# A change to a kernel

A Trainium2 kernel in Tile. Each change is traced through the code before it is run; then its result is given, and at the end why.

## The reference

~~~python
import jax, jax.numpy as jnp
from jax import lax
import numpy as np
D_MODEL = 1024
BATCH = 1
SEQ = 1024
DEPTH = 2
N_A_LAYERS = DEPTH // 2
N_B_LAYERS = DEPTH - N_A_LAYERS
CONV_WIDTH = 31
CONV_CH = D_MODEL
HEAD_DIM = 64
HEADS_PER_GROUP = D_MODEL // HEAD_DIM
ATTN_WIDTH = HEADS_PER_GROUP * HEAD_DIM
DILATED_GROUPS = ((128, 1), (512, 4), (2048, 16))
N_GROUPS = len(DILATED_GROUPS)
Q_WIDTH = N_GROUPS * ATTN_WIDTH
BLOCK = 128
ALIBI_MAX_EXP = 8.0
ALPHA = (2.0 * DEPTH) ** 0.25
BETA = (8.0 * DEPTH) ** -0.25
LN_EPS = 1e-5
kernel_name = "yoco_conformer_conv_dilated_attn_deepnorm"
def layer_norm(x, g, b):
    xf = x.astype(jnp.float32)
    mu = jnp.mean(xf, axis=-1, keepdims=True)
    xc = xf - mu
    var = jnp.mean(xc * xc, axis=-1, keepdims=True)
    y = xc * lax.rsqrt(var + LN_EPS) * g.astype(jnp.float32) + b.astype(jnp.float32)
    return y.astype(x.dtype)
def alibi_slopes(n_heads):
    h = jnp.arange(1, n_heads + 1, dtype=jnp.float32)
    return jnp.exp2(-ALIBI_MAX_EXP * h / n_heads)
def conformer_conv_branch(x, w_in, b_in, w_dw, b_dw, ln_g, ln_b, w_out, b_out):
    h = x @ w_in + b_in
    a, a_gate, z = jnp.split(h, 3, axis=-1)
    u = a * jax.nn.sigmoid(a_gate)
    u = lax.conv_general_dilated(
        u, w_dw[:, None, :].astype(u.dtype), window_strides=(1,),
        padding=((CONV_WIDTH - 1, 0),),
        dimension_numbers=('NWC', 'WIO', 'NWC'),
        feature_group_count=CONV_CH) + b_dw
    u = jax.nn.silu(layer_norm(u, ln_g, ln_b))
    return (u * jax.nn.silu(z)) @ w_out + b_out
def dilated_window_attention(q, k, v, slopes, window, dilation):
    B, S, H, hd = q.shape
    n_back = window // dilation
    span = dilation * BLOCK
    s_pad = -(-S // span) * span
    L = s_pad // dilation
    nb = L // BLOCK
    pad = ((0, 0), (0, s_pad - S), (0, 0), (0, 0))
    def to_blocks(t):
        t = jnp.pad(t.astype(jnp.float32), pad).reshape(B, L, dilation, H, hd)
        return t.transpose(0, 2, 1, 3, 4).reshape(B, dilation, nb, BLOCK, H, hd)
    def with_prev(t):
        prev = jnp.pad(t[:, :, :-1], ((0, 0), (0, 0), (1, 0), (0, 0), (0, 0), (0, 0)))
        return jnp.concatenate([prev, t], axis=3)
    qb = to_blocks(q)
    kk = with_prev(to_blocks(k))
    vv = with_prev(to_blocks(v))
    scores = jnp.einsum('brnqhd,brnkhd->brnhqk', qb, kk) * (hd ** -0.5)
    qi = jnp.arange(BLOCK)[:, None]
    kj = jnp.arange(2 * BLOCK)[None, :]
    dist = qi + BLOCK - kj
    band = (dist >= 0) & (dist <= n_back)
    first = (jnp.arange(nb) == 0)[:, None, None]
    valid = band[None] & ~(first & (kj < BLOCK)[None])
    bias = -slopes[:, None, None] * (dilation * dist).astype(jnp.float32)[None]
    scores = jnp.where(valid[None, None, :, None], scores + bias, -jnp.inf)
    m = jnp.max(scores, axis=-1, keepdims=True)
    p = jnp.exp(scores - m)
    denom = jnp.sum(p, axis=-1, keepdims=True)
    o = jnp.einsum('brnhqk,brnkhd->brnqhd', p / denom, vv)
    lse = (m + jnp.log(denom))[..., 0]
    o = o.reshape(B, dilation, L, H, hd).transpose(0, 2, 1, 3, 4).reshape(B, s_pad, H, hd)[:, :S]
    lse = lse.transpose(0, 1, 2, 4, 3).reshape(B, dilation, L, H).transpose(0, 2, 1, 3)
    lse = lse.reshape(B, s_pad, H)[:, :S]
    return o, lse
def dilated_attention_branch(x, w_in, w_out, b_out, k_shared, v_shared):
    B, S, _ = x.shape
    h = x @ w_in
    q = h[..., :Q_WIDTH].reshape(B, S, N_GROUPS, HEADS_PER_GROUP, HEAD_DIM)
    z = h[..., Q_WIDTH:]
    slopes = alibi_slopes(HEADS_PER_GROUP)
    outs, lses = [], []
    for g, (window, dilation) in enumerate(DILATED_GROUPS):
        o, l = dilated_window_attention(q[:, :, g], k_shared[:, :, g], v_shared[:, :, g],
                                        slopes, window, dilation)
        outs.append(o)
        lses.append(l)
    wts = jax.nn.softmax(jnp.stack(lses, axis=0), axis=0)
    o = jnp.sum(wts[..., None] * jnp.stack(outs, axis=0), axis=0)
    o = o.reshape(B, S, ATTN_WIDTH).astype(x.dtype)
    return (o * jax.nn.silu(z)) @ w_out + b_out
def setup_inputs(seed: int = 0) -> dict:
    key = jax.random.key(seed)
    ks = jax.random.split(key, 16)
    f32 = jnp.float32
    nrm = lambda k, shape: jax.random.normal(k, shape, dtype=f32)
    C, D = CONV_CH, D_MODEL
    return {
        "x": nrm(ks[0], (BATCH, SEQ, D)),
        "a_w_in": nrm(ks[1], (N_A_LAYERS, D, 3 * C)) * D ** -0.5,
        "a_b_in": 0.02 * nrm(ks[2], (N_A_LAYERS, 3 * C)),
        "a_w_dw": nrm(ks[3], (N_A_LAYERS, CONV_WIDTH, C)) * CONV_WIDTH ** -0.5,
        "a_b_dw": 0.02 * nrm(ks[4], (N_A_LAYERS, C)),
        "a_ln_g": 1.0 + 0.02 * nrm(ks[5], (N_A_LAYERS, C)),
        "a_ln_b": 0.02 * nrm(ks[6], (N_A_LAYERS, C)),
        "a_w_out": nrm(ks[7], (N_A_LAYERS, C, D)) * (C ** -0.5 * BETA),
        "a_b_out": 0.02 * nrm(ks[8], (N_A_LAYERS, D)),
        "kv_w": nrm(ks[9], (D, 2 * Q_WIDTH)) * D ** -0.5,
        "b_w_in": nrm(ks[10], (N_B_LAYERS, D, Q_WIDTH + ATTN_WIDTH)) * D ** -0.5,
        "b_w_out": nrm(ks[11], (N_B_LAYERS, ATTN_WIDTH, D)) * (ATTN_WIDTH ** -0.5 * BETA),
        "b_b_out": 0.02 * nrm(ks[12], (N_B_LAYERS, D)),
        "post_ln_g": 1.0 + 0.02 * nrm(ks[13], (DEPTH, D)),
        "post_ln_b": 0.02 * nrm(ks[14], (DEPTH, D)),
    }
def reference(x, a_w_in, a_b_in, a_w_dw, a_b_dw, a_ln_g, a_ln_b, a_w_out, a_b_out,
              kv_w, b_w_in, b_w_out, b_b_out, post_ln_g, post_ln_b):
    B, S, _ = x.shape
    k_shared = v_shared = None
    for layer in range(DEPTH):
        if layer < N_A_LAYERS:
            i = layer
            y = conformer_conv_branch(x, a_w_in[i], a_b_in[i], a_w_dw[i], a_b_dw[i],
                                      a_ln_g[i], a_ln_b[i], a_w_out[i], a_b_out[i])
        else:
            if layer == N_A_LAYERS:
                kv = (x @ kv_w).reshape(B, S, 2, N_GROUPS, HEADS_PER_GROUP, HEAD_DIM)
                k_shared, v_shared = kv[:, :, 0], kv[:, :, 1]
            i = layer - N_A_LAYERS
            y = dilated_attention_branch(x, b_w_in[i], b_w_out[i], b_b_out[i], k_shared, v_shared)
        x = layer_norm(ALPHA * x + y, post_ln_g[layer], post_ln_b[layer])
    return x
_drawn_inputs = setup_inputs
def setup_inputs(seed=0):
    import zlib
    import numpy as np
    out = dict(_drawn_inputs(seed))
    spreads = {}
    factors = {'a_b_in': 8.0,
     'a_b_dw': 8.0,
     'a_ln_g': 8.0,
     'a_ln_b': 8.0,
     'a_b_out': 4.204,
     'b_b_out': 4.089}
    for name, (base, spread) in spreads.items():
        noise = np.random.default_rng([zlib.crc32(name.encode()), seed]).standard_normal(out[name].shape)
        drawn = base * np.exp(spread * noise) if base else spread * noise
        out[name] = __import__('jax').numpy.asarray(drawn.astype(out[name].dtype))
    for name, factor in factors.items():
        out[name] = (out[name] * factor).astype(out[name].dtype)
    return out
~~~

## The kernel

This version passes the check below. Parts that the changes do not touch are left out, as marked.

~~~python
import heapq
from contextlib import ExitStack
import numpy as np
import concourse.bass as bass
import concourse.tile as tile
from concourse import mybir
from concourse._compat import with_exitstack
F32 = mybir.dt.float32
F32R = mybir.dt.float32r
AF = mybir.ActivationFunctionType
OP = mybir.AluOpType
P = 128
D = 1024
T = 1024
KT = D // P
TAPS = 31
HEADS = 16
PAIRS = HEADS // 2
HD = 64
# ... lines 20 to 23 left out
PAD = 32
N_POOL = [1, 11, 4, 15, 1, 14, 14, 15, 8, 8, 8, 6, 7, 17, 12, 22]
# ... lines 26 to 38 left out
class Box:
    pass
class Step:
    def __init__(self, eng, cost, fn, prio, table, take):
        self.eng, self.cost, self.fn, self.prio, self.table, self.take = eng, cost, fn, prio, table, take
        self.waits, self.then, self.users, self.frees = 0, [], 0, []
class Order:
    def __init__(self, bufs):
        self.bufs, self.steps = bufs, []
    def add(self, eng, cost, fn, prio, after=(), take=None, frees=(), table=None):
        step = Step(eng, cost, fn, prio, table, take)
        for o in after:
            step.waits += 1
            o.then.append(step)
        for o in frees:
            self.free(step, o)
        self.steps.append(step)
        return step
    def free(self, step, held):
        step.frees.append(held)
        held.users += 1
    def run(self):
        heaps, free_at, events, live = {}, {}, [], dict.fromkeys(self.bufs, 0)
        table, now, order = None, 0.0, []
        for i, step in enumerate(self.steps):
            step.key = (step.prio, i)
            heap = heaps.setdefault(step.eng, [])
            free_at[step.eng] = 0.0
            if not step.waits:
                heapq.heappush(heap, (step.key, step))
        while True:
            for eng, heap in heaps.items():
# ... lines 71 to 73 left out
                while heap:
                    key, step = heapq.heappop(heap)
                    if step.take and live[step.take] >= self.bufs[step.take]:
                        skipped.append((key, step))
# ... lines 78 to 80 left out
                    cost = step.cost
                    if step.table and step.table != table:
                        cost, table = cost + 1.3, step.table
                    step.start = now
                    free_at[eng] = now + cost
                    order.append(step)
                    for i, other in enumerate({o.eng: None for o in step.then}):
                        heapq.heappush(events, (now + cost + LATENCY[eng, other], len(order), i, other, step))
                    if step.frees:
                        heapq.heappush(events, (now + cost + (2.0 if eng == "dma" else RELEASE), len(order), -1, None, step))
# ... lines 91 to 97 left out
            while events and events[0][0] <= now:
                _, _, _, other, step = heapq.heappop(events)
                for o in step.frees if other is None else ():
# ... lines 101 to 103 left out
                for o in step.then:
                    if o.eng == other:
                        o.waits -= 1
                        if not o.waits:
                            heapq.heappush(heaps[other], (o.key, o))
        assert len(order) == len(self.steps), "no order"
        self.end = now
        return order
@with_exitstack
def block_kernel(ctx: ExitStack, tc: tile.TileContext, x, xT, a_w_in, a_vec, a_w_out, rows,
                 w_k, w_q, w_z, w_v1, w_v23, b_w_out, cst, dist, out, dbg=None):
    nc = tc.nc
    consts = ctx.enter_context(tc.tile_pool(name="consts", bufs=1))
    xpool = ctx.enter_context(tc.tile_pool(name="xpool", bufs=4))
    wpool = ctx.enter_context(tc.tile_pool(name="wpool", bufs=2))
    big = ctx.enter_context(tc.tile_pool(name="big", bufs=5))
    temp = ctx.enter_context(tc.tile_pool(name="temp", bufs=2))
    small = ctx.enter_context(tc.tile_pool(name="small", bufs=2))
    half = ctx.enter_context(tc.tile_pool(name="half", bufs=40))
    psum = ctx.enter_context(tc.tile_pool(name="psum", bufs=1, space=bass.MemoryType.PSUM))
    dram = ctx.enter_context(tc.tile_pool(name="dram", bufs=1, space=bass.MemoryType.DRAM))
    x1_d = dram.tile([T, D], F32, name="x1_d")
    rd_d = dram.tile([PAIRS, 2 * T], F32, name="rd_d")
    o_d = [dram.tile([PAIRS, P, T], F32, name=f"o_d{i}") for i in range(2)]
    order = Order(dict(raw=2, whi=2, wlo=2, pj=4, av=2, cv=2, b4=5, tb0=2, tb1=2, hp=40, xt=4, bias=2))
    def on(eng, cost, prio, after=(), **kw):
        return lambda fn: order.add(eng, cost, fn, prio, after, **kw)
    def slot(tag, after=()):
        return order.add("none", 0.0, lambda: None, (0,), after, take=tag)
    def load(dst, src):
        return nc.sync.dma_start(dst, src)
    def f32(ap):
        return ap.bitcast(F32)
    def hp(name, dt=F32):
        return half.tile([P, 512], dt, name=name, tag="hp")
    def tp(name, i, dt=F32):
        return temp.tile([P, 512], dt, name=name, tag=f"tb{i}")
    def b4(name, dt=F32):
        return big.tile([P, 1024], dt, name=name, tag="b4")
    def bank(name, tag, bufs=2):
        return psum.tile([P, 512], F32, name=name, tag=tag, bufs=bufs)
    def pj(name):
        return bank(name, "pj", 4)
    def xtile(name, dt=F32R):
        return xpool.tile([P, KT, 512], dt, name=name, tag="xt")
    cs = consts.tile([P, 2, P], F32, name="cs")
    ident, ones = cs[:, 0, :], cs[:, 1, :]
    av = consts.tile([P, 3 * KT + KT * TAPS + 3 * KT], F32, name="av")
    b_in = av[:, 0:24]
    w_dw = av[:, 24:24 + 248].rearrange("p (c s) -> p c s", s=TAPS)
    b_dw = av[:, 272:280]
    ln_g = av[:, 280:288]
    ln_b = av[:, 288:296]
    eps = consts.tile([P, 1], F32, name="eps")
    dst = consts.tile([P, GROUPS, 256], F32, name="dst")
    order.add("dve", 0.05, lambda: nc.vector.memset(eps, EPS), (0, 0))
    vec_in = order.add("dma", 0.4, lambda: load(av, a_vec), (1, 0.9))
    cst_in = order.add("dma", 0.4, lambda: load(cs, cst), (1, 1.9))
    dst_in = order.add("dma", 1.1, lambda: load(dst, dist), (1, 30))
    count = dict(weight=0, temp=0, unit=0)
    def step_no(what):
        count[what] += 1
        return count[what] - 1
    class Weight:
        def __init__(self, src, shape, pieces=1, hi_eng="act", spare=False):
            n = step_no("weight")
# ... lines 170 to 173 left out
            for i in range(pieces):
                self.piece(n, src, shape, i, pieces, hi_eng, hi_cost, lo_eng, lo_cost)
        def piece(self, n, src, shape, i, pieces, hi_eng, hi_cost, lo_eng, lo_cost):
            s = slice(i * shape[0] // pieces, (i + 1) * shape[0] // pieces)
            last = i == pieces - 1
            @on("dma", 1.46 / pieces, (1, n) if pieces == 1 else (1, 0.5, 2 * i + 0.5), take=None if i else "raw")
            def fetch():
                if i == 0:
                    self.raw = wpool.tile([P] + shape, F32, name="wraw", tag="raw")
                load(self.raw[:, s], src[:, s])
            self.first = self.first if i else fetch
            @on(hi_eng, hi_cost, (0.5, n), [fetch], take=None if i else "b4" if self.spare else "whi")
            def hi():
                if i == 0:
                    self.hi = self.part("whi", shape)
                if hi_eng == "act":
                    nc.scalar.activation(self.hi[:, s], self.raw[:, s], AF.Copy)
                else:
                    nc.gpsimd.tensor_scalar(self.hi[:, s], self.raw[:, s], 1.0, None, op0=OP.mult)
            @on(lo_eng, lo_cost, (0.5, n), [hi], take=None if i else "b4" if self.spare else "wlo", frees=[self.first] if last else [])
            def lo():
                if i == 0:
                    self.lo = self.part("wlo", shape)
                eng = nc.gpsimd if lo_eng == "pool" else nc.vector
                eng.tensor_sub(self.lo[:, s], self.raw[:, s], f32(self.hi[:, s]))
            self.steps.append([hi, lo])
        def part(self, name, shape):
            if self.spare:
                return b4(name, F32R).rearrange("p (k n) -> p k n", n=shape[1])
            return wpool.tile([P] + shape, F32R, name=name, tag=name)
# ... lines 204 to 208 left out
    class Bank:
        first = last = t = None
# ... lines 211 to 215 left out
    def project(name, w, src, h, prio):
        b = Bank()
        def part(k):
            @on("pe", 0.648, prio + (k,), ([b.last] if k else []) + w.ready(k, KT) + src.steps[h][k],
                take=None if k else "pj", frees=w.slots + src.slots[h] if k == KT - 1 else [])
            def mm():
                if k == 0:
                    b.t = pj(name)
                for i, (u, v) in enumerate(((w.hi, src.hi), (w.hi, src.lo), (w.lo, src.hi))):
                    nc.tensor.matmul(b.t, lhsT=u[:, k, :], rhs=v[h][:, k, :],
                                     start=k == 0 and i == 0, stop=k == KT - 1 and i == 2)
            b.first, b.last = b.first or mm, mm
# ... lines 228 to 231 left out
    def load_x(h, k):
        o = Box()
# ... lines 234 to 238 left out
        def hi():
            if k == 0:
                X.hi[h], X.lo[h] = xtile("xh"), xtile("xl")
            nc.scalar.activation(X.hi[h][:, k, :], o.t, AF.Copy)
# ... lines 243 to 245 left out
        X.steps[h].append([hi, lo])
    a_first = Weight(a_w_in[0], COLS, pieces=FIRST)
    for h in range(2):
        X.slots[h] = [slot("xt"), slot("xt")]
        for k in range(KT):
            load_x(h, k)
    U, Y, Z = {}, {}, {}
    def glu(c, h, pa, pg):
        u, s = U[c], slice(PAD + h * 512, PAD + (h + 1) * 512)
        @on("act", 0.57, (0, 1), [pg.last, u.pad, vec_in], frees=[pg.first], table="sigmoid")
        def sig():
            nc.scalar.activation(u.t[:, s], pg.t, AF.Sigmoid, bias=b_in[:, 8 + c:9 + c])
        @on("dve", 0.66, (0, 1), [sig, pa.last], frees=[pa.first])
        def mul():
            nc.vector.scalar_tensor_tensor(u.t[:, s], pa.t, b_in[:, c:c + 1], u.t[:, s], op0=OP.add, op1=OP.mult)
        u.half.append(mul)
    def unit_a(c):
        n = step_no("unit")
        wa = Weight(a_w_in[c], COLS) if c else a_first
        wg = Weight(a_w_in[8 + c], COLS)
        u = U[c] = Box()
        u.half = []
        @on("dve", 0.07, (0, 0, n), take="b4")
        def pad():
            u.t = big.tile([P, PAD + T], F32, name="u", tag="b4")
            nc.vector.memset(u.t[:, 0:PAD], 0.0)
        u.pad = pad
# ... lines 273 to 275 left out
            glu(c, h, pa[h], pg[h])
    def unit_z(c):
        n = step_no("unit")
        w = Weight(a_w_in[16 + c], COLS)
        for h in range(2):
            half_z(c, h, project("pz", w, X, h, (1, n, h)))
    def half_z(c, h, pz):
        z = Z[c, h] = Box()
        @on("act", 0.57, (0, 1), [pz.last, vec_in], take="hp", frees=[pz.first], table="silu")
        def silu():
            z.t = hp("z")
            nc.scalar.activation(z.t, pz.t, AF.Silu, bias=b_in[:, 16 + c:17 + c])
        z.step = silu
    for what in PE_ORDER:
        (unit_a if what[0] == "a" else unit_z)(int(what[1]))
    mean, var = [Bank(), Bank()], [Bank(), Bank()]
    def conv(c, h, n_pool, merged, idx):
        u, y, o, w = U[c], Box(), Box(), w_dw[:, c, :]
        Y[c, h] = y
        lone = (c, h) == (KT - 1, 1)
        def tap(s):
            f = PAD + 512 * h - s
            return u.t[:, f:f + 512], w[:, TAPS - 1 - s:TAPS - s]
        @on("act", 0.61, (1, idx), u.half[:h + 1], take="hp")
        def begin():
            y.t = hp("y")
            src, wc = tap(0)
            nc.scalar.activation(y.t, src, AF.Identity, bias=b_dw[:, c:c + 1], scale=wc)
        y.first = y.last = begin
        def pool_tap(s):
            i, q = step_no("temp") % 2, Box()
            @on("act", 0.61, (1, idx, s), u.half[:h + 1], take=f"tb{i}")
            def product():
                src, wc = tap(s)
                q.t = tp("cvt", i)
                nc.scalar.activation(q.t, src, AF.Copy, scale=wc)
            @on("pool", 1.22, (1, idx, s), [product, y.last], frees=[product])
            def plus():
                nc.gpsimd.tensor_add(y.t, y.t, q.t)
            y.last = plus
        def dve_tap(s, last):
            @on("dve", 0.67, (1, idx, s), [last] if last else u.half[:h + 1],
                take="cv" if s == n_pool and not lone else None)
            def step():
                src, wc = tap(s)
                if s == n_pool:
                    o.t = y.t if lone else bank("cva", "cv")
                if s == n_pool and merged:
                    nc.vector.tensor_scalar(o.t, src, wc, None, op0=OP.mult)
                else:
                    nc.vector.scalar_tensor_tensor(y.t if s == TAPS - 1 and not merged else o.t, src, wc,
                                                   y.t if s == n_pool else o.t, op0=OP.mult, op1=OP.add)
            return step
        for s in range(1, n_pool):
            pool_tap(s)
        first = last = None if merged else y.last
        for s in range(n_pool, TAPS):
            last = dve_tap(s, last)
            if s == n_pool:
                first = last
        if merged:
            last = order.add("dve", 0.62, lambda: nc.vector.tensor_add(y.t, y.t, o.t), (1, idx, TAPS), [last, y.last])
        for held in [u.pad] if lone else [first, u.pad]:
            order.free(last, held)
        b = mean[h]
        @on("pe", 0.86, (0, 0), [last, cst_in] + ([b.last] if b.first else []), take=None if b.first else "av")
        def mm(start=b.first is None, stop=len([1 for k in Y if k[1] == h]) == KT):
            if start:
                b.t = bank("mp", "av")
            nc.tensor.matmul(b.t, lhsT=ones, rhs=y.t, start=start, stop=stop)
        b.first, b.last = b.first or mm, mm
    def stats(h, idx):
        b = var[h]
        def square(c):
            y, q, i = Y[c, h], Box(), step_no("temp") % 2
            @on("dve", 0.6, (1, idx), [mean[h].last], frees=[mean[h].first])
            def center():
                nc.vector.tensor_sub(y.t, y.t, mean[h].t)
            @on("act", 0.52, (0, 2), [center], take=f"tb{i}")
            def sq():
                q.t = tp("sq", i)
                nc.scalar.activation(q.t, y.t, AF.Square)
            q.first = q.last = sq
            return q
        def join(q, q2):
            @on("pool", 1.22, (0, 2), [q.last, q2.last], frees=[q2.first])
            def plus():
                nc.gpsimd.tensor_add(q.t, q.t, q2.t)
            q.last = plus
        def total(q, end):
            @on("pe", 0.86, (0, 1), [q.last] + ([b.last] if b.first else []), take=None if b.first else "cv", frees=[q.first])
            def mm(start=b.first is None):
                if start:
                    b.t = bank("vp", "cv")
                nc.tensor.matmul(b.t, lhsT=ones, rhs=q.t, start=start, stop=end)
            b.first, b.last = b.first or mm, mm
        held = None
        for c in range(KT):
            q = square(c)
            if c < SUMS[h] and held is None:
                held = q
                continue
            if held:
                join(held, q)
                q, held = held, None
            total(q, c == KT - 1)
        @on("act", 0.55, (0, 2), [b.last], table="sqrt")
        def root():
# ... lines 384 to 390 stand in the diff
        y, z, g, b = Y[c, h], Z[c, h], Box(), var[h]
# ... lines 392 to 398 stand in the diff
        def mul():
            nc.gpsimd.tensor_mul(y.t, y.t, z.t)
        @on("act", 0.52, (0, 2), [mul], take="hp")
        def hi():
            g.hi = hp("uh", F32R)
            nc.scalar.activation(g.hi, y.t, AF.Copy)
        @on("dve", 0.6, (0.5, c), [hi], take="hp", frees=[y.first])
        def lo():
            g.lo = hp("ul", F32R)
            nc.vector.tensor_sub(g.lo, y.t, f32(g.hi))
        g.steps = g.slots = [hi, lo]
        UA[c, h] = g
    for idx, group in enumerate(DVE_ORDER):
        for i in range(0, len(group), 2):
            what, n = group[i], int(group[i + 1])
            if what in "cd":
                conv(n, int(what == "d"), N_POOL[len(Y)], MERGED[len(Y)], idx)
            elif what == "s":
                stats(n, idx)
            else:
                for c in range(KT):
                    apply(c, n, idx)
    class Rows:
        def __init__(self, layer, tag, after):
            self.t, self.step, self.slots = {}, {}, []
            width = 512 if tag == "hp" else 1024
            for n in range(3):
                for o in range(0, D, width):
                    self.row(layer, n, o, width, tag, after)
        def row(self, layer, n, o, width, tag, after):
            @on("dma", 0.73 * width / 512, (0, 1), after, take=tag)
            def fetch():
                t = hp("row") if tag == "hp" else b4("row")
# ... lines 432 to 436 left out
            self.slots.append(fetch)
            if n == 0:
                @on("dve", 0.34 * width / 512, (0, 3), [fetch])
                def scale():
                    for i in range(width // 512):
                        t = self.t[n, o // 512 + i]
                        nc.vector.tensor_scalar(t, t, 1.0 / ALPHA, None, op0=OP.mult)
                step = scale
            for i in range(width // 512):
                self.step[n, o // 512 + i] = step
    class Out:
        def __init__(self, h, row, src, prio):
            self.h, self.row, self.src, self.prio = h, row, src, prio
            self.r, self.ready, self.held, self.stat = {}, {}, {}, {}
            self.st = [Box() for _ in range(4)]
            self.scaled = set()
        def fetch(self, xsrc, j, ch, tile_of, after, take):
            row, h = self.row, self.h
            @on("dma", 0.73, (0, 2), after, take=take)
# ... lines 456 to 459 left out
            def plus():
                nc.gpsimd.tensor_add(self.r[j, ch], self.r[j, ch], row.t[0, ch])
            self.ready[j, ch] = plus
            self.held[j, ch] = [get] if take else after
        def product(self, ch, kps, weight_of, banks, jk=False, end=False):
            ws = {kp: weight_of(ch, kp) for kp in kps}
            todo = [(kp, j) for kp in kps for j in range(4)]
            if jk:
                cut = len(kps) - 2
                todo = todo[:4 * cut] + [(kp, j) for j in range(4) for kp in kps[cut:]]
            n = step_no("unit")
            for i, (kp, j) in enumerate(todo):
                self.part(ch, kp, j, ws[kp], banks[j], kp == kps[0], kp == kps[-1], n, i, end)
        def part(self, ch, kp, j, w, b, start, stop, n, i, end):
            src, h = self.src, self.h
            ks = (2 * kp, 2 * kp + 1)
            @on("pe", 1.296, self.prio + (n, i), w.ready() + [s for k in ks for s in src[k, h].steps] +
                ([] if start else [b.last]), take=b.tag if start else None,
                frees=w.slots + ([s for k in ks for s in src[k, h].slots] if end else []))
            def mm():
                if start:
                    b.t = bank("po", b.tag, 4 if b.tag == "pj" else 2)
                for k in ks:
                    uh, ul = (v[:, j * P:(j + 1) * P] for v in (src[k, h].hi, src[k, h].lo))
                    for m, (u, v) in enumerate(((uh, w.hi), (ul, w.hi), (uh, w.lo))):
                        nc.tensor.matmul(b.t, lhsT=u, rhs=v[:, k % 2, :],
                                         start=start and k == ks[0] and m == 0, stop=stop and k == ks[1] and m == 2)
            b.first, b.last = mm if start else b.first, mm
# ... lines 488 to 490 left out
        def evac(self, j, ch, b, final):
# ... lines 492 to 494 left out
            def add():
                r = self.r[j, ch]
                if scaled:
                    nc.vector.tensor_add(r, r, b.t)
                else:
                    nc.vector.scalar_tensor_tensor(r, r, ALPHA, b.t, op0=OP.mult, op1=OP.add)
# ... lines 501 to 508 left out
        def norm(self, j, dst_d, turned=None, paths={}):
# ... lines 510 to 515 left out
            def root():
# ... lines 517 to 525 left out
        def finish(self, j, ch, shift, dst_d, turned, path):
# ... lines 527 to 536 left out
            def bias():
# ... lines 538 to 550 left out
    def turn_x1(h, j, ch, r, ready):
# ... lines 552 to 559 left out
        def view(t):
            return t[h][:, 4 * ch:4 * ch + 4, j * P:(j + 1) * P]
# ... lines 562 to 599 left out
        return Weight(src, shape, hi_eng="pool")
# ... lines 601 to 637 left out
    def keep_q(o, g, h, b):
        s = slice(h * 512, (h + 1) * 512)
        def keep(i, own, other):
            def views():
                hi, lo, src = o.qs[i][own, s], o.qs[i][other, s], b.t[own]
                if g == 0:
                    hi, lo = (v.rearrange("p (j r i) -> p j r i", r=4, i=32) for v in (hi, lo))
                    src = src.rearrange("p (j i r) -> p j r i", r=4, i=32)
                return hi, lo, src
            @on("act", 0.48, (5, 1), [b.last], take=None if h else "b4")
            def high():
                if h == 0:
                    o.qs[i] = b4(f"qs{i}", F32R)
                hi, lo, src = views()
                nc.scalar.activation(hi, src, AF.Copy)
            @on("dve", 0.6, (5, 1), [high], frees=[b.first])
            def low():
                hi, lo, src = views()
                nc.vector.tensor_sub(lo, src, f32(hi))
# ... lines 657 to 661 left out
    def score(ps, o, i, q, k):
        r = slice(64 * i, 64 * i + 64)
        nc.tensor.matmul(ps, lhsT=q(o.qs[i]), rhs=k(o.kd[i]), start=True, stop=False)
        nc.tensor.matmul(ps, lhsT=q(o.qs[i])[r], rhs=k(o.kl)[r], start=False, stop=True)
    def reduce_in(s, ps, bias, acc):
        nc.vector.tensor_tensor_reduce(s, ps, bias, op0=OP.add, op1=OP.max, scale=1.0, scalar=NEG,
                                       accum_out=acc)
    def bias_of(a, g, i):
        o = Box()
        @on("pool", 1.03, (5, 0), [dst_in], take="bias")
        def make():
            o.t = small.tile([P, 256], F32, name="bias")
            nc.gpsimd.tensor_scalar(o.t, dst[:, g, :], slope(2 * a.p + i), None, op0=OP.mult)
        o.step = make
        return o
    def scores1(a, o, gate):
        m1 = Box()
        def part(i, m, bias):
            b = Bank()
            span = {j: (256 * (j % 2) + (0 if j else P), 256 * (j % 2) + 256) for j in (2 * m, 2 * m + 1)}
            h = m // 2
            @on("pe", 0.44, (2.8, a.p, 1), sum((o.k_steps[v] for v in range(h + 1)), o.q_steps[h] + gate),
                take="cv", frees=[o.k_slots[i], o.q_slots[i], o.kl_slot])
            def mm():
                b.t = bank("ps", "cv")
                for j, (f, e) in span.items():
                    score(b.t[:, f:e], o, i, lambda t: t[:, j * P:(j + 1) * P],
                          lambda t: t[:, max(j - 1, 0) * P:(j + 1) * P])
            @on("dve", 0.7, (5, 0), [mm, bias.step], take="hp", frees=[mm, bias.step])
            def best():
                sb = a.s1[i, m] = hp("s1")
                if "m1" not in a.__dict__:
                    a.m1 = small.tile([P, 2, 8], F32, name="m1")
                for j, (f, e) in span.items():
                    reduce_in(sb[:, f:e], b.t[:, f:e], bias.t[:, 256 - (e - f):], a.m1[:, i, j:j + 1])
            a.s1_slot[i, m] = best
            a.scored.append(best)
        for i in range(2):
            bias = bias_of(a, 0, i)
            for m in range(4):
                part(i, m, bias)
    def scores23(a, g, o, gate):
        def part(i, key, cost, dcost, todo, bias, cut, name, h):
            b = Bank()
            @on("pe", cost, (2.8, a.p, 1 + g), sum((o.k_steps[v] for v in range(h + 1)), o.q_steps[h] + gate),
                take="cv", frees=[o.k_slots[i], o.q_slots[i], o.kl_slot])
            def mm():
                b.t = bank("ps", "cv")
                for c, q, k, n, r in todo:
                    score(b.t[:, c], o, i, lambda t: t[:, q], lambda t: t[:, k])
            @on("dve", dcost, (5, 0), [mm, bias.step], take="hp", frees=[mm, bias.step])
            def best():
                if "m23" not in a.__dict__:
                    a.m23 = small.tile([P, 2, 2, 2, 4], F32, name="m23")
                a.s[name] = hp("s2")
                for c, q, k, n, r in todo:
                    reduce_in(a.s[name][:, c], b.t[:, c], bias.t[:, cut:], a.m23[:, g - 1, i, n, r:r + 1])
            a.s_slot[name] = best
            a.scored.append(best)
        for i in range(2):
            bias = bias_of(a, g, i)
            part(i, None, 0.86, 0.83, [(slice(r * P, (r + 1) * P), slice(r, 512, 4), slice(r, 512, 4), 0, r)
                                       for r in range(4)], bias, P, (i, g, 0), 0)
            for rr in range(2):
                part(i, None, 0.44, 0.7, [(slice((r % 2) * 256, (r % 2) * 256 + 256), slice(512 + r, T, 4), slice(r, T, 4), 1, r)
                                          for r in (2 * rr, 2 * rr + 1)], bias, 0, (i, g, 1 + rr), 1)
    def swap(dst_t, src_t):
        for u in range(4):
            for v in range(4):
                nc.vector.tensor_copy(dst_t[32 * u:32 * u + 32, :, :, v], src_t[32 * v:32 * v + 32, :, :, u])
    def soft(a):
        @on("dve", 1.25, (5, 0), a.scored)
        def first():
            a.mx = small.tile([P, 2, 2, 4], F32, name="mx")
            nc.vector.tensor_max(a.mx, a.m23[:, 0], a.m23[:, 1])
            a.my = small.tile([P, 2, 2, 4], F32, name="my")
            swap(a.my, a.mx)
        @on("dve", 1.35, (5, 0), [first])
        def second():
            a.nm = small.tile([P, 2, 2, 4], F32, name="nmx")
            nc.vector.tensor_max(a.nm, a.my, a.m1.rearrange("p i (n a) -> p i n a", a=4))
            nc.vector.tensor_scalar(a.nm, a.nm, -SCALE, None, op0=OP.mult)
# ... lines 744 to 747 left out
        def exp1(i, m):
            @on("act", 0.98, (6, a.p, i, 0), [second], table="exp")
            def step():
                for j in (2 * m, 2 * m + 1):
                    s = a.s1[i, m][:, 256 * (j % 2) + (0 if j else P):256 * (j % 2) + 256]
                    k = (slice(None), i, j // 4, slice(j % 4, j % 4 + 1))
                    nc.scalar.activation(s, s, AF.Exp, scale=SCALE, bias=a.nm[k], accum_out=a.d1[k])
            a.e1[i, m] = step
        def exp23(i, r, g):
            @on("act", 0.88, (6, a.p, i, 1), [second], table="exp")
            def step():
                for n, s in ((0, a.s[i, g, 0][:, r * P:(r + 1) * P]),
                             (1, a.s[i, g, 1 + r // 2][:, (r % 2) * 256:(r % 2) * 256 + 256])):
                    nc.scalar.activation(s, s, AF.Exp, scale=SCALE, bias=a.nm2[:, i, n, r:r + 1],
                                         accum_out=a.d23[:, g - 1, i, n, r:r + 1])
            a.e23[i, r, g] = step
        for i in range(2):
            for m in range(4):
                exp1(i, m)
            for rr in range(2):
                for g in (1, 2):
                    for r in (2 * rr, 2 * rr + 1):
                        exp23(i, r, g)
        @on("dve", 1.6, (5, 0), list(a.e1.values()) + list(a.e23.values()))
        def recip():
# ... lines 773 to 778 left out
            nc.vector.reciprocal(a.rd, dy)
        o = Box()
        @on("pe", 0.11, (2.8, a.p, 5), [recip], take="cv")
        def flip():
            o.t = bank("rdt", "cv")
# ... lines 784 to 792 left out
    def vals(srcs, cols, gate, n, end=False):
# ... lines 794 to 796 left out
        def part(t, kh, i):
            b = pv[t // 2]
            done = kh == 1 and t in (3, 7)
            @on("pe", 1.31, n + (i,), ws[kh].ready() + [s for k in range(4 * kh, 4 * kh + 4) for s in X1.steps[t // 4][k]] +
                ([b.last] if b.last else []), take=None if b.first else "pj",
                frees=ws[kh].slots + (X1.slots[t // 4] if done else []))
            def mm(first=b.first is None):
                if first:
                    b.t = pj("pv")
                o = b.t[:, (t % 2) * 256:(t % 2) * 256 + 256]
                for kk in range(4):
                    k = 4 * kh + kk
                    for m, (u, w) in enumerate(((X1.hi, ws[kh].hi), (X1.lo, ws[kh].hi), (X1.hi, ws[kh].lo))):
                        nc.tensor.matmul(o, lhsT=cols(u, t, k), rhs=w[:, kk, :],
                                         start=k == 0 and m == 0 and t % 2 == 0,
                                         stop=k == KT - 1 and m == 2 and t % 2 == 1, skip_group_check=True)
            b.first, b.last = b.first or mm, mm
        def keep(t):
            b, v = pv[t // 2], vs[t]
            def views():
                src = b.t[:, (t % 2) * 256:(t % 2) * 256 + 256].rearrange("p (a d) -> p a d", d=HD)
                return v.t[:, :, 0:HD], v.t[:, :, HD:], src
            @on("act", 0.27, (5, 1), [b.last] + gate, take="hp")
            def high():
                v.t = hp("v", F32R).rearrange("p (a d) -> p a d", d=P)
                hi, lo, src = views()
                nc.scalar.activation(hi, src, AF.Copy)
            @on("dve", 0.34, (5, 1), [high], frees=[b.first])
            def low():
                hi, lo, src = views()
                nc.vector.tensor_sub(lo, src, f32(hi))
            v.slot, v.step = high, low
        if end:
            todo = [(t, kh) for half_t in range(2) for kh in range(2) for t in range(4 * half_t, 4 * half_t + 4)]
        else:
            todo = [(t, kh) for kh in range(2) for t in range(8)]
# ... lines 833 to 842 left out
    def gate_z(a, gate):
        w = weight_b(w_z[a.p], COLS)
        n = fill()
        def keep(h, b):
            @on("act", 0.48, (5, 1), [b.last] + gate, take="hp", frees=[b.first], table="silu")
            def silu():
# ... lines 849 to 877 left out
    def attend1(a, i):
# ... lines 879 to 882 left out
        def part(m, prev):
# ... lines 884 to 920 left out
    def attend23(a, i):
        o1, bs = a.o1[i], {}
        def part(rr, g, r, prev):
# ... lines 924 to 946 left out
        def merge(rr, n, b, use):
            @on("dve", 0.34, (5, 0), [use, o1[n].step], frees=[b.first])
            def plus():
                o = o1[n].t.rearrange("p (m r i) -> p r m i", r=4, i=32)[:, 2 * rr:2 * rr + 2]
                nc.vector.tensor_add(o, o, b.t.rearrange("p (r n m i) -> p r n m i", n=2, m=4, i=32)[:, :, n])
# ... lines 952 to 968 left out
        for rr in range(2):
# ... lines 970 to 975 left out
    def finish(a, n):
        q, last = Box(), a.p == PAIRS - 1
# ... lines 978 to 983 left out
        def scale():
# ... lines 985 to 1018 left out
        a.p, a.s1, a.s, a.s1_slot, a.s_slot, a.o1 = p, {}, {}, {}, {}, {}
        a.scored, a.e1, a.e23, a.flip, a.done1, a.done23, a.turned = [], {}, {}, [], {}, {0: [], 1: []}, {}
        a.sz, a.sz_step, a.op, a.op_slot, a.finished, a.stored = {}, {}, {}, {}, [], []
        last = p == PAIRS - 1
# ... lines 1023 to 1049 left out
    for h in range(2):
        def fetch_u(h=h):
            def part(i):
                @on("dma", 5.1, (0.5, h, i), stored + ub[h].slots)
                def get():
                    if i == 0:
                        ub[h].t = [xtile("uhb"), xtile("ulb")]
                        for k in range(KT):
                            UB[k, h].hi, UB[k, h].lo = (t[:, k, :] for t in ub[h].t)
                    load(f32(ub[h].t[i][:, 0:PAIRS - 1, :]),
                         o_d[i][0:PAIRS - 1, :, h * 512:(h + 1) * 512].rearrange("k p t -> p k t"))
                return get
# ... lines 1062 to 1113 left out
        for step in steps:
# ... lines 1115 to 1151 left out
def kernel(**inputs):
# ... lines 1153 to 1156 left out
    for name, a in layout(**{n: np.asarray(v) for n, v in inputs.items()}).items():
        arrays[f"in_{name}_dram"] = a
        args.append(nc.dram_tensor(f"in_{name}_dram", a.shape, mybir.dt.from_np(a.dtype),
                                   kind="ExternalInput").ap())
    args.append(nc.dram_tensor("out_0_dram", (T, D), F32, kind="ExternalOutput").ap())
# ... lines 1162 to 1165 left out
~~~

## The check

Each version is built for the chip and then run in the instruction-level simulator with its race detector on. The run must end, and the outputs must be finite and agree with the reference within bounds. A version can fail by a data race, a semaphore race, a deadlock, NaN or inf, wrong values, a read of memory that it has not written, or a refusal by the build. The simulator fills memory that was never written with NaN and refuses most reads of bytes that still belong to an earlier tile. Tile gives a tile its slot at its first write; tiles of one tag take their slots in the order in which the code first writes them, while other ready work may be reordered; a deadlock over slots is found when the kernel is built.

## Change 1, to the kernel above

~~~diff
--- before.py
+++ after.py
@@ -384,7 +384,7 @@
             nc.scalar.activation(b.t, b.t, AF.Sqrt, bias=eps)
         @on("dve", 0.6, (0.5, 0), [root])
         def inverse():
-            nc.vector.reciprocal(b.t, b.t)
+            nc.vector.tensor_copy(b.t, b.t)
         b.last = inverse
     UA = {}
     def apply(c, h, idx):
@@ -392,7 +392,7 @@
         @on("dve", 0.6, (1, idx, c), [b.last], frees=[b.first])
         def norm():
             nc.vector.tensor_mul(y.t, y.t, b.t)
-        @on("act", 0.6, (0, 2), [norm], table="silu")
+        @on("act", 0.71, (0, 2), [norm], table="silu")
         def swish():
             nc.scalar.activation(y.t, y.t, AF.Silu, bias=ln_b[:, c:c + 1], scale=ln_g[:, c:c + 1])
         @on("pool", 1.2, (0, c), [swish, z.step], frees=[z.step])
~~~

### Trace

1. The diff, hunk by hunk.
   - Hunk 1, in `inverse()` of `stats(h, idx)`: `nc.vector.reciprocal(b.t, b.t)` becomes `nc.vector.tensor_copy(b.t, b.t)`. Same engine, same PSUM tile of tag "cv" (`bank("vp", "cv")`, [128, 512] fp32, one 2 KiB bank), same step and dependencies.
   - Hunk 2, in `apply(c, h, idx)`: the model cost of the "act" step `swish` goes from 0.6 to 0.71. No operand, buffer or index changes; only `Order.run` reads this number.

2. What does `b.t` hold when `inverse` runs? `total` accumulates `nc.tensor.matmul(b.t, lhsT=ones, rhs=q.t, start=start, stop=end)` over the squares of the centered y. Then `root` does `nc.scalar.activation(b.t, b.t, AF.Sqrt, bias=eps)`. The content of `ones` comes from the input `cst`, whose layout is not printed. The mean matmul uses the same `ones` and its result is subtracted directly in `center`, so the matrix must carry 1/1024. Hence b.t = sqrt(var + eps), a standard deviation per token, repeated on all partitions.

3. Is the copy legal? Input and output are one fp32 PSUM tile with identical access patterns. The Trainium skill's PSUM page allows VectorE to read and write PSUM with 4-byte dtypes, and limits it to one PSUM tensor input; the copy has one. An exact in-place overlap raises the question of the two-port mode writing ahead of its reads. That mode needs both operands in SBUF, so it cannot engage on PSUM. The copy leaves every element as it was, and no build refusal arises from it.

4. Does ordering change around it? `root` runs on act and `inverse` waits `[root]`; `b.last = inverse` then gates `norm` through `[b.last]`. Tile tracks the read and write of `b.t` by the copy as it did for the reciprocal, so ACT to DVE on that bank is ordered. `norm` follows on the same engine with a tracked read-after-write. No race opens here.

5. What does `norm` then compute? `nc.vector.tensor_mul(y.t, y.t, b.t)` multiplies the centered value by b.t. The reference requires `xc * lax.rsqrt(var + LN_EPS)`. With the reciprocal, xc/std; with the copy, xc*std. The ratio between the two is std² = var + eps per token. Does a later line undo this? `swish` reads `y.t` with `scale=ln_g`, `bias=ln_b`, then `mul` multiplies by z, and `hi`/`lo` split the product. No printed line divides by b.t.

6. Could var be about 1, hiding the difference? For u = a * sigmoid(gate): a has variance near 1 from x @ w_in plus a bias of spread 0.16, and the sigmoid of a near-unit gate has mean square near 0.29, so u has variance about 0.3. The conv has 31 taps of variance 1/31, giving about 0.3 in the interior, plus b_dw of spread 0.02 * 8 = 0.16, variance 0.026. So var is near 0.32 and std near 0.57. At t = 0 only one tap sees data, so var is near 0.03 to 0.04.
   The normalized value should have unit spread; here it has spread near 0.32, a threefold shrink, and far less in the first tokens. It then meets ln_g near 8, as a_ln_g is scaled by 8, so the SiLU argument falls from spread 8 to about 2.6.

7. Does the error reach the output? The branch is (silu(...) * silu(z)) @ w_out with BETA = 16^-0.25 = 0.5. With gains of 8, silu(ln) has rms near 5.6 and silu(z) rms near 0.6, so y has rms around 1.7, comparable to ALPHA * x = 1.41 x. Shrinking the branch to about a third changes the post-norm x1 by tens of percent, both per element and in direction. Layer norm cannot remove that, because the x term keeps its size. All tokens carry it into k, q, v and the output.

8. Could NaN or inf come first? Values shrink or stay moderate; Sqrt still takes var + eps > 0; later softmax code is unaffected in form. Everything stays finite.

9. Can the 0.71 cost hurt? In `run`, `free_at[eng] = now + cost` and the event times shift, so the static emission order may change. Steps still wait on `o.waits` and on `live[step.take] >= self.bufs[step.take]`, so dependencies and modelled slot counts hold. The `assert len(order) == len(self.steps)` could fire only if the heuristic order stuck; parts of `run` are left out, so a small chance of a changed slot order remains, with no printed evidence of it.

10. Weighing: the missing inverse is certain on every schedule and lies on the sole path to x1; the re-timed order is only a remote possibility of a build failure. The forecast is finite outputs well outside the bounds.

Verdict before the run: it gives wrong values (chance of passing: 2 in 100).

### Result

The version gave wrong values.

~~~text
output 0 (1, 1024, 1024): relative error 5.203e-01 (under 2e-2 is asked for); farthest at (0, 0, 718): 1.1308130025863647 for -2.4239578247070312
~~~

## Why change 1 failed

Another version passed the same check. Against the failing version (the hunks that bear on the fault; 7 others are left out):

~~~diff
--- before.py
+++ after.py
@@ -382,9 +431,9 @@
         @on("act", 0.55, (0, 2), [b.last], table="sqrt")
         def root():
             nc.scalar.activation(b.t, b.t, AF.Sqrt, bias=eps)
-        @on("dve", 0.6, (0.5, 0), [root])
+        @on("dve", 3.26, (0.5, 0), [root])
         def inverse():
-            nc.vector.tensor_copy(b.t, b.t)
+            nc.vector.reciprocal(b.t, b.t)
         b.last = inverse
     UA = {}
     def apply(c, h, idx):
~~~

The reference needs `xc * lax.rsqrt(var + LN_EPS)`. In the kernel, `root` turns the accumulated variance in `b.t` into sqrt(var + eps). `inverse` should then replace it by its reciprocal, but the failing version runs `nc.vector.tensor_copy(b.t, b.t)`, which leaves the deviation in place.

`norm` does `nc.vector.tensor_mul(y.t, y.t, b.t)` and so multiplies the centred value by the deviation. The result is wrong by a factor of var + eps per token. No printed line divides it out again.

`swish` scales that by `ln_g` and adds `ln_b`, and the branch is added to `ALPHA * x`. The following layer norm cannot restore the proportion between the two terms. The values stay finite, and the message gives relative error 5.203e-01 where under 2e-2 is asked; that exact size was not derived.

The repair's `nc.vector.reciprocal(b.t, b.t)` cures this. The new cost of 3.26 feeds only the ordering model. The deciding rule is arithmetic, from the reference and the kernel code.

A chip would be harmed too: the copy is legal there and preserves the deviation, so the same wrong formula is computed. That is not run.

The trace in hindsight. Step 5 decided it: deviation multiplied in place of its inverse. Steps 6 and 7 recount correctly: variance near 0.32, 0.035 at the first token, SiLU argument spread from 8 to about 2.6, branch rms near 1.7 beside 1.41.

Step 10 is false in "lies on the sole path to x1": x1 also receives `ALPHA * x` directly, as step 7 says; the fault lies on the convolution branch alone.

The value 1/1024 in `ones` (step 2) was inferred, since `layout` is left out. Step 9 rested partly on omitted lines of `run`. The result settles its doubt for this version: the build found an order with 0.71. Whether the passing version keeps 0.71 is not printed, as seven of its hunks are left out.

To carry over. When a change swaps the function of an in-place step such as `inverse`, write down what the tile holds before and after and compare the consumer's formula with the reference, even though shapes, engine and dependencies are unchanged.
